# A change to a kernel

A Trainium2 kernel in Tile for eight cores. Each change is traced through the code before it is run; then its result is given, and at the end why.

## The inputs

From the reference program:

~~~python
D_MODEL = 1024
BATCH = 1
SEQ = 2048
DEPTH = 1
D_MIX = D_MODEL
SB_HEADS = 8
SB_HEAD_DIM = 64
SB_WIDTH = SB_HEADS * SB_HEAD_DIM
DF_HEADS = 4
DF_HEAD_DIM = 64
DF_V_DIM = 2 * DF_HEAD_DIM
DF_QK_WIDTH = DF_HEADS * 2 * DF_HEAD_DIM
DF_WIDTH = DF_HEADS * DF_V_DIM
IN_COLS = 4 * SB_WIDTH + 2 * DF_QK_WIDTH + 2 * DF_WIDTH
BLOCK_Q = 128
EPS = 1e-6
kernel_name = "hybrid_stickbreak_diffattn_adaln_block"
_drawn_inputs = setup_float32
def setup_float32(seed: int = 0) -> dict:
    key = jax.random.key(0)
    ks = jax.random.split(key, 16)
    f32 = jnp.float32
    d = D_MODEL
    return {
        "x": jax.random.normal(ks[0], (BATCH, SEQ, d), f32),
        "c": jax.random.normal(ks[1], (BATCH, d), f32),
        "norm_g": 1.0 + 0.02 * jax.random.normal(ks[2], (DEPTH, d), f32),
        "w_ada": 0.5 * d ** -0.5 * jax.random.normal(ks[3], (DEPTH, d, 3 * d), f32),
        "b_ada": 0.01 * jax.random.normal(ks[4], (DEPTH, 3 * d), f32),
        "w_in": d ** -0.5 * jax.random.normal(ks[5], (DEPTH, d, IN_COLS), f32),
        "q_norm_g": 1.0 + 0.02 * jax.random.normal(ks[6], (DEPTH, DF_HEAD_DIM), f32),
        "k_norm_g": 1.0 + 0.02 * jax.random.normal(ks[7], (DEPTH, DF_HEAD_DIM), f32),
        "lambda_q1": 0.1 * jax.random.normal(ks[8], (DEPTH, DF_HEAD_DIM), f32),
        "lambda_k1": 0.1 * jax.random.normal(ks[9], (DEPTH, DF_HEAD_DIM), f32),
        "lambda_q2": 0.1 * jax.random.normal(ks[10], (DEPTH, DF_HEAD_DIM), f32),
        "lambda_k2": 0.1 * jax.random.normal(ks[11], (DEPTH, DF_HEAD_DIM), f32),
        "subln_g": 1.0 + 0.02 * jax.random.normal(ks[12], (DEPTH, DF_V_DIM), f32),
        "w_out": D_MIX ** -0.5 * jax.random.normal(ks[13], (DEPTH, D_MIX, d), f32),
    }
def setup_float32(seed=0):
    import zlib
    import numpy as np
    out = dict(_drawn_inputs(seed))
    spreads = {}
    factors = {'norm_g': 6.337,
     'b_ada': 6.082,
     'q_norm_g': 8.0,
     'k_norm_g': 8.0,
     'lambda_q1': 5.718,
     'lambda_k1': 64.0,
     'lambda_q2': 64.0,
     'subln_g': 36.298,
     'lambda_k2': 8.0}
    for name, (base, spread) in spreads.items():
        noise = np.random.default_rng([zlib.crc32(name.encode()), seed]).standard_normal(out[name].shape)
        drawn = base * np.exp(spread * noise) if base else spread * noise
        out[name] = __import__('jax').numpy.asarray(drawn.astype(out[name].dtype))
    for name, factor in factors.items():
        out[name] = (out[name] * factor).astype(out[name].dtype)
    return out
def setup_inputs():
    return {k: jnp.asarray(v).astype(jnp.bfloat16) for k, v in setup_float32(0).items()}
~~~

## The kernel

This version passes the check below.

~~~python
import itertools
import math
import ml_dtypes
import numpy as np
import concourse.bass as bass
from concourse import mybir
from concourse.libnrt import TRN2_NUM_CORES_PER_NODE, PhysicalAddress, get_dma_mask_from_physical, logical_to_physical_core_id
AF = mybir.ActivationFunctionType
OP = mybir.AluOpType
AX = mybir.AxisListType
BF = mybir.dt.bfloat16
FH = mybir.dt.float16
F32 = mybir.dt.float32
ALL = ("core_a", "core_b", "hbm")
GROUPS = [list(range(8))]
NEG = -1.0e30
EPS = 1e-6
LAM_INIT = 0.8 - 0.6 * math.exp(0.0)
NW = 512
C_SQ, C_SK, C_DQ, C_DK, C_SV, C_SG, C_DG, C_DV = 0, 64, 128, 192, 256, 320, 384, 448
def input_shard_spec():
    return {"w_ada": (None, None, ALL), "b_ada": (None, ALL)}
def _tables():
    i = np.arange(128)
    r, c = i[:, None], i[None, :]
    ident = (r == c).astype(np.float32)
    m_gt = np.where(r > c, NEG, 0.0)
    m_lt = np.where(c > r, NEG, 0.0)
    zero = np.zeros((128, 128))
    bft = np.stack([ident, m_gt, zero, zero, zero, m_lt, np.where(r >= c, -NEG, 0.0)], 1).astype(ml_dtypes.bfloat16)
    before = (r < c).astype(np.float32)
    tri = (r >= c).astype(np.float32)
    dmat = (r == c - 1).astype(np.float32) - ident
    edge = ((r == 127) & (c == 0)).astype(np.float32)
    shift = (r == c - 1).astype(np.float32)
    cpat = np.where(c < 16, 1.0, np.where((c == 16) & (r == 127), 1.0, 0.0))
    fht = np.stack([ident, tri, 0.5 * dmat, 0.5 * edge, 0.5 * shift, cpat, before], 1).astype(np.float16)
    s = np.arange(2048)
    slope = np.stack([(2.0 ** (-2.0 * (core // 2 + 1))) * s for core in range(8)]).astype(np.float16)
    parity = np.array([[1.0 - core % 2, core % 2] for core in range(8)], np.float32)
    return bft, fht, slope, parity
def kernel(tc, ins, outs):
    nc = tc.nc
    out = outs[0]
    x, w_in, w_out, w_ada = ins["x"], ins["w_in"], ins["w_out"], ins["w_ada"]
    bft_np, fht_np, slope_np, par_np = _tables()
    bft_d = nc.inline_tensor(bft_np, name="tab_bf")
    fht_d = nc.inline_tensor(fht_np, name="tab_fh")
    slope_d = nc.inline_tensor(slope_np, name="tab_slope")
    par_d = nc.inline_tensor(par_np, name="tab_par")
    mm = nc.tensor.matmul
    ET = mybir.EngineType
    with (
        tc.sbuf_pool(name="const", bufs=1) as cp,
        tc.sbuf_pool(name="work", bufs=2) as wp,
        tc.sbuf_pool(name="work4", bufs=6) as wp4,
        tc.psum_pool(name="big", bufs=6) as pb,
        tc.psum_pool(name="acc", bufs=1) as pa,
        tc.manual_schedule(engines={ET.Activation, ET.PE, ET.DVE, ET.Pool}),
    ):
        pid = nc.sync.partition_id()
        pid2, pidm = pid // 2, pid % 2
        def big(dtype=F32, shape=(128, 512)):
            return pb.tile(list(shape), dtype, tag="big", name="big")
        pre = tc.sbuf_pool(name="pre", bufs=1)
        pp = pre.__enter__()
        bft = cp.tile([128, 7, 128], BF, name="bft")
        fht = cp.tile([128, 7, 128], FH, name="fht")
        xo = pp.tile([128, 2, 1024], BF, name="xo")
        wa = pp.tile([128, 8, 384], BF, name="wa")
        W = pp.tile([128, 8, NW], BF, name="W")
        cT = cp.tile([128, 8], BF, name="cT")
        ba = cp.tile([128, 3], BF, name="ba")
        ng = cp.tile([128, 8], BF, name="ng")
        w3 = w_in[0, :, :].rearrange("(k p) c -> p k c", p=128)
        def load_x(h, eng, p):
            for c in (2 * h, 2 * h + 1):
                eng.dma_start(out=xo[(c % 2) * 64 : (c % 2) * 64 + 64, h, :], in_=x[0, bass.ds(p * 64 + c * 512, 64), :])
        wa3 = w_ada[0, :, :].rearrange("(k p) c -> p k c", p=128)
        nc.scalar.dma_start(out=wa[:, 0:4, :], in_=wa3[:, 0:4, :])
        load_x(0, nc.sync, pid)
        nc.sync.dma_start(out=wa[:, 4:8, :], in_=wa3[:, 4:8, :])
        nc.scalar.dma_start(out=cT[:], in_=ins["c"][0, :].rearrange("(k p) -> p k", p=128), allow_slow_non_contiguous=True)
        nc.scalar.dma_start(out=ba[:], in_=ins["b_ada"][0, :].rearrange("(k p) -> p k", p=128), allow_slow_non_contiguous=True)
        nc.scalar.dma_start(out=fht[:, 0, :], in_=fht_d[:, 0, :])
        for c0, src in ((C_SQ, 0), (C_SK, 512), (C_DQ, 2048), (C_DK, 2560)):
            nc.sync.dma_start(out=W[:, :, c0 : c0 + 64], in_=w3[:, :, bass.ds(pid * 64 + src, 64)])
        nc.sync.dma_start(out=ng[:], in_=ins["norm_g"][0, :].rearrange("(k p) -> p k", p=128), allow_slow_non_contiguous=True)
        apid = nc.scalar.partition_id()
        apid2, apidm = apid // 2, apid % 2
        def second_loads():
            for t in (xo[0:1, 1, 0:1], xo[64:65, 1, 0:1], W[0:1, 0, 256:512], fht[0:1, 1, 0:1], bft[0:1, 0, 0:1]):
                nc.vector.memset(t, 0.0)
            load_x(1, nc.sync, pid)
            for c0, src in ((C_SV, 1024), (C_SG, 1536), (C_DV, 3072), (C_DG, 3584)):
                nc.sync.dma_start(out=W[:, :, c0 : c0 + 64], in_=w3[:, :, bass.ds(pid * 64 + src, 64)])
            nc.sync.dma_start(out=fht[:, 1:7, :], in_=fht_d[:, 1:7, :])
            nc.sync.dma_start(out=bft[:], in_=bft_d[:])
        QA = cp.tile([128, 2048], FH, name="QA")
        KA = cp.tile([128, 2048], FH, name="KA")
        qkT = cp.tile([128, 2, 2048], FH, name="qkT")
        qT, kT = qkT[:, 0, :], qkT[:, 1, :]
        phalf = cp.tile([128, 8], F32, name="phalf")
        nc.vector.memset(phalf[:], -0.5)
        warm = cp.tile([128, 1], F32, name="warm")
        nc.scalar.activation(warm[:], phalf[:, 0:1], AF.Square)
        gq = cp.tile([64, 2], BF, name="gq")
        nc.sync.dma_start(out=gq[:, 0:1], in_=ins["q_norm_g"][0, :].unsqueeze(1))
        nc.sync.dma_start(out=gq[:, 1:2], in_=ins["k_norm_g"][0, :].unsqueeze(1))
        lamv = cp.tile([128, 4, 64], BF, name="lamv")
        for i, n in enumerate(("lambda_q1", "lambda_k1", "lambda_q2", "lambda_k2")):
            nc.sync.dma_start(out=lamv[:, i, :], in_=ins[n][0:1, :].broadcast_to([128, 64]))
        for t in (KA, QA):
            nc.vector.memset(t[64:128, :], 0.0)
        Y = cp.tile([128, 16, NW], FH, name="Y")
        Vt = cp.tile([128, 16, 130], FH, name="Vt")
        nc.vector.memset(Vt[:, :, 128:130], 1.0)
        onf = cp.tile([128, 128], F32, name="onf")
        nc.vector.memset(onf[:], 1.0)
        nc.vector.memset(KA[96:97, :], 1.0)
        subg = cp.tile([128, 64], BF, name="subg")
        nc.sync.dma_start(out=subg[:], in_=ins["subln_g"][0:1, bass.ds(pidm * 64, 64)].broadcast_to([128, 64]))
        par = cp.tile([128, 2], F32, name="par")
        nc.sync.dma_start(out=par[:], in_=par_d[bass.ds(pid, 1), :].broadcast_to([128, 2]))
        ident, m_gt, p_ge = bft[:, 0, :], bft[:, 1, :], bft[:, 6, :]
        m_lt = bft[:, 2:6, :].rearrange("p a k -> p (a k)")
        identh, tri, dmat, edge, shift, cpat, before = (fht[:, i, :] for i in range(7))
        small = cp.tile([128, 3], F32, name="small")
        pm = big()
        for j in range(3):
            for k in range(8):
                mm(pm[:, j : j + 1], wa[:, k, j * 128 : (j + 1) * 128], cT[:, k : k + 1], start=k == 0, stop=k == 7)
        ss = cp.tile([128, 2], F32, name="ss")
        rr = cp.tile([128, 2], F32, name="rr")
        xs = pp.tile([128, 2, 1024], FH, name="xs")
        xTo = pp.tile([128, 4, 8, 64], FH, name="xTo")
        xT = [cp.tile([128, 8, 8, 64], FH, name=f"xT{c}") for c in range(4)]
        alls = cp.tile([128, 8, 3], F32, name="alls")
        ss2 = cp.tile([128, 2], F32, name="ss2")
        def prep_sq(h):
            sq = pp.tile([128, 1024], BF, name=f"sqx{h}")
            nc.scalar.activation(sq[:, 0:512], xo[:, h, 0:512], AF.Square, accum_out=ss[:, h : h + 1])
            nc.vector.scalar_tensor_tensor(sq[:, 512:], xo[:, h, 512:], 1.0, xo[:, h, 512:], OP.mult, OP.mult, accum_out=ss2[:, h : h + 1])
        def prep(h):
            nc.vector.tensor_tensor(ss[:, h : h + 1], ss[:, h : h + 1], ss2[:, h : h + 1], OP.add)
            nc.vector.tensor_scalar(ss[:, h : h + 1], ss[:, h : h + 1], 1.0 / 1024, EPS, OP.mult, OP.add)
            nc.gpsimd.tensor_tensor(rr[:, h : h + 1], ss[:, h : h + 1], phalf[:, 0:1], OP.pow)
        def prep_x(h):
            nc.vector.tensor_scalar_mul(xs[:, h, :], xo[:, h, :], rr[:, h : h + 1])
        def prep_t(h):
            for g, copy in ((0, nc.vector.tensor_copy), (4, nc.scalar.copy)):
                tp = big(FH, (128, 4, 128))
                for k in range(4):
                    nc.tensor.transpose(tp[:, k, :], xs[:, h, (g + k) * 128 : (g + k + 1) * 128], identh)
                copy(
                    xTo[:, 2 * h : 2 * h + 2, g : g + 4, :].rearrange("p t k s -> p k t s"),
                    tp[:].rearrange("p k (t s) -> p k t s", t=2),
                )
        ctx0 = tc.collective(replica_groups=GROUPS, shared_outs=[alls[:]] + [t[:] for t in xT], sems=6)
        cc = ctx0.__enter__()
        prep_sq(0)
        prep(0)
        prep_x(0)
        nc.vector.tensor_tensor(small[:], pm[:, 0:3], ba[:], OP.add)
        prep_t(0)
        idle = big()
        for k in range(6):
            mm(idle[:], identh, xs[:, 0, 0:512], start=True, stop=True)
        mod = cp.tile([128, 24], F32, name="mod")
        A = cp.tile([128, 8], F32, name="A")
        shb = pp.tile([128, 8, 128], FH, name="shb")
        Wp = cp.tile([128, 8, NW], FH, name="Wp")
        bias = cp.tile([128, NW], F32, name="bias")
        accn = [0]
        def acc_bank():
            accn[0] += 1
            return pa.tile([128, 512], F32, name="accA" if accn[0] % 2 else "accB")
        VG = (256, NW)
        bT = cp.tile([128, 1], F32, name="bT")
        def proj_sb(c, fill=(), half=None):
            ps = big()
            q0 = c * 512
            fill = list(fill)
            if half:
                fill = [lambda: None, half]
            for k in range(8):
                mm(ps[:], Wp[:, k, 0:128], xT[c][:, k, :, :].rearrange("p r s -> p (r s)"), start=k == 0, stop=k == 7)
                if k % 2 and fill:
                    fill.pop(0)()
            nc.scalar.activation(kT[0:64, q0 : q0 + 512], ps[64:128, :], AF.Identity, bias=bT[64:128, :])
            nc.scalar.activation(qT[0:64, q0 : q0 + 512], ps[0:64, :], AF.Identity, bias=bT[0:64, :], scale=0.125)
        def proj(b, part, fill=()):
            a, e = part
            c, i = b // 4, b % 4
            ps = acc_bank()
            fill = list(fill)
            for k in range(8):
                lt = xT[c][:, k, 2 * i : 2 * i + 2, :].rearrange("p r s -> p (r s)")
                mm(ps[:, 0 : e - a], lt, Wp[:, k, a:e], start=k == 0, stop=k == 7)
                if k % 2 and fill:
                    fill.pop(0)()
            nc.vector.tensor_tensor(Y[:, b, a:e], ps[:, 0 : e - a], bias[:, a:e], OP.add)
            for u in fill:
                u()
        def proj_d(c, hf, fill=()):
            ps = acc_bank()
            fill = list(fill)
            for i in range(2):
                for k in range(8):
                    lt = xT[c][:, k, 4 * hf + 2 * i : 4 * hf + 2 * i + 2, :].rearrange("p r s -> p (r s)")
                    mm(ps[:, i * 128 : i * 128 + 128], lt, Wp[:, k, C_DQ : C_DQ + 128], start=k == 0, stop=k == 7)
                    if k % 4 == 3 and fill:
                        fill.pop(0)()
            b = 4 * c + 2 * hf
            nc.vector.tensor_tensor(
                Y[:, b : b + 2, C_DQ : C_DQ + 128], ps[:, 0:256].rearrange("p (b d) -> p b d", b=2),
                bias[:, C_DQ : C_DQ + 128].unsqueeze(1).broadcast_to([128, 2, 128]), OP.add,
            )
            for u in fill:
                u()
        def fold_qk():
            pbias = big()
            for c0 in (C_DQ, C_DK):
                for k in range(8):
                    mm(pbias[:, c0 : c0 + 64], shb[:, k, :], W[:, k, c0 : c0 + 64], start=k == 0, stop=k == 7)
            for k in range(8):
                mm(pbias[:, 0:1], W[:, k, 0:128], shb[:, k, 0:1], start=k == 0, stop=k == 7)
            nc.vector.tensor_copy(bias[:, 128:256], pbias[:, 128:256])
            nc.vector.tensor_scalar_mul(bT[0:64, :], pbias[0:64, 0:1], 0.125)
            nc.vector.tensor_copy(bT[64:128, :], pbias[64:128, 0:1])
        def scale_qk():
            for k in range(8):
                nc.vector.tensor_scalar_mul(Wp[:, k, 0:256], W[:, k, 0:256], A[:, k : k + 1])
        def scale_vg():
            for k in range(8):
                nc.vector.tensor_scalar_mul(Wp[:, k, 256:NW], W[:, k, 256:NW], A[:, k : k + 1])
        def fold_vg():
            pbias = big()
            for c0 in (C_SV, C_SG, C_DV, C_DG):
                for k in range(8):
                    mm(pbias[:, c0 - 256 : c0 - 192], shb[:, k, :], W[:, k, c0 : c0 + 64], start=k == 0, stop=k == 7)
            nc.scalar.copy(bias[:, 256:NW], pbias[:, 0:256])
        ns, yns = {}, {}
        gqk = cp.tile([64, 1], F32, name="gqk")
        def norms_a(c, hf):
            yq = Y[:, 4 * c + 2 * hf : 4 * c + 2 * hf + 2, C_DQ : C_DQ + 128]
            if hf == 0:
                ns[c] = wp.tile([128, 8], F32, name="s2n")
            sq = wp.tile([128, 2, 128], F32, name="sqn")
            nc.vector.tensor_tensor(sq[:], yq, yq, OP.mult)
            s1 = wp.tile([128, 4], F32, name="s1n")
            nc.vector.tensor_reduce(s1[:], sq[:].rearrange("p b (j d) -> p (b j) d", j=2), AX.X, OP.add)
            nc.vector.tensor_scalar(s1[:], s1[:], 1.0 / 64, EPS, OP.mult, OP.add)
            nc.gpsimd.tensor_tensor(ns[c][:, 4 * hf : 4 * hf + 4], s1[:], phalf[:, 0:4], OP.pow)
        def norms_b(c):
            bs = slice(4 * c, 4 * c + 4)
            yn = yns[c] = wp.tile([128, 4, 2, 64], FH, name="yn")
            nc.vector.tensor_tensor(
                yn[:], Y[:, bs, C_DQ : C_DQ + 128].rearrange("p b (j d) -> p b j d", j=2),
                ns[c][:].rearrange("p (b j) -> p b j", j=2).unsqueeze(3).broadcast_to([128, 4, 2, 64]), OP.mult,
            )
        def transposes(c):
            q0 = c * 512
            yn = yns[c]
            tp = big(FH, (128, 4, 128))
            for i in range(4):
                nc.tensor.transpose(tp[:, i, :], yn[:, i, :, :].rearrange("p j d -> p (j d)"), identh)
            tpf = tp[:].rearrange("p a s -> p (a s)")
            nc.scalar.copy(KA[0:64, q0 : q0 + 512], tpf[64:128, :])
            nc.vector.tensor_scalar_mul(QA[0:64, q0 : q0 + 512], tpf[0:64, :], gqk[:])
        def gather(c):
            cc.remote_dma_broadcast_einops(xT[c][:], xTo[:, c, :, :], remote_sem=cc.sems[c], repeat="R p k s -> S p k R s")
        cc.remote_dma_broadcast_einops(alls[:], small[:], remote_sem=cc.sems[4], repeat="R p f -> S p R f")
        for k, sem in ((0, cc.sems[0]), (4, cc.sems[5])):
            cc.remote_dma_broadcast_einops(xT[0][:, k : k + 4], xTo[:, 0, k : k + 4, :], remote_sem=sem, repeat="R p k s -> S p k R s")
        cc.wait_inc(cc.sems[4], 16, acquire=[alls[:]])
        gather(1)
        for t in (qT, kT):
            nc.gpsimd.memset(t[64:128, :], 0.0)
        nc.gpsimd.memset(QA[64:65, :], 1.0)
        nc.sync.dma_start(out=KA[64:65, :], in_=slope_d[bass.ds(pid, 1), :])
        nc.vector.tensor_copy(mod[:].rearrange("p (r j) -> p r j", j=3), alls[:])
        second_loads()
        nc.vector.tensor_scalar_add(A[:], mod[:, 8:16], 1.0)
        nc.vector.tensor_tensor(A[:], A[:], ng[:], OP.mult)
        nc.scalar.copy(shb[:], mod[:, 0:8].unsqueeze(2).broadcast_to([128, 8, 128]))
        cc.wait_inc(cc.sems[0], 16, acquire=[xT[0][:, 0:4]])
        cc.wait_inc(cc.sems[5], 16, acquire=[xT[0][:, 4:8]])
        scale_qk()
        proj_sb(0, half=fold_qk)
        cc.wait_inc(cc.sems[1], 16, acquire=[xT[1][:]])
        proj_d(0, 0)
        proj_d(0, 1)
        prep_sq(1)
        nc.scalar.activation(warm[:], phalf[:, 0:1], AF.Softplus)
        prep(1)
        norms_a(0, 0)
        proj_d(1, 0)
        prep_x(1)
        proj_d(1, 1)
        norms_a(0, 1)
        nc.vector.scalar_tensor_tensor(gqk[:], gq[:, 0:1], 0.125, gq[:, 1:2], OP.mult, OP.mult)
        proj_sb(1)
        prep_t(1)
        gather(2)
        gather(3)
        scale_vg()
        fold_vg()
        norms_b(0)
        cc.wait_inc(cc.sems[2], 16, acquire=[xT[2][:]])
        cc.wait_inc(cc.sems[3], 16, acquire=[xT[3][:]])
        ctx0.__exit__(None, None, None)
        lp = cp.tile([128, 2, 64], F32, name="lp")
        ls = cp.tile([128, 2], F32, name="ls")
        subs = cp.tile([128, 64], F32, name="subs")
        def lam_sums():
            nc.vector.tensor_tensor(lp[:], lamv[:, 0::2, :], lamv[:, 1::2, :], OP.mult)
            nc.vector.tensor_reduce(ls[:], lp[:], AX.X, OP.add)
            nc.vector.tensor_scalar_min(ls[:], ls[:], 88.0)
            nc.vector.tensor_scalar_mul(subs[:], subg[:], 0.5 * (1.0 - LAM_INIT))
        le, lam, nlam, kap, fac, epsk, thr = (cp.tile([128, 2 - (n > 0)], F32, name=f"dc{n}") for n in range(7))
        def head_constants():
            nc.scalar.activation(le[:], ls[:], AF.Exp)
            v = nc.vector
            return [
                lambda: v.scalar_tensor_tensor(lam[:], le[:, 0:1], LAM_INIT, le[:, 1:2], OP.add, OP.subtract),
                lambda: v.tensor_scalar_mul(nlam[:], lam[:], -1.0),
                lambda: v.tensor_tensor(kap[:], lam[:], nlam[:], OP.max),
                lambda: v.tensor_scalar_max(kap[:], kap[:], 1.0),
                lambda: v.reciprocal(kap[:], kap[:]),
                lambda: v.scalar_tensor_tensor(fac[:], nlam[:], par[:, 1:2], par[:, 0:1], OP.mult, OP.add),
                lambda: v.tensor_tensor(fac[:], fac[:], kap[:], OP.mult),
                lambda: v.tensor_scalar(epsk[:], kap[:], kap[:], EPS, OP.mult, OP.mult),
                lambda: v.tensor_scalar_mul(thr[:], kap[:], 2.0**60),
                lambda: v.tensor_scalar_max(epsk[:], epsk[:], 1.0e-30),
                lambda: v.tensor_scalar(thr[:], thr[:], thr[:], 2.0, OP.mult, OP.mult),
            ]
        pre.__exit__(None, None, None)
        late = tc.sbuf_pool(name="late", bufs=1, reuse_waits="tile")
        lp_ = late.__enter__()
        wr = lp_.tile([128, 8, 512], BF, name="wr")
        xr = cp.tile([128, 4, 512], BF, name="xr")
        def late_loads():
            nc.scalar.dma_start(out=wr[:], in_=w_out[0, :, :].rearrange("(k p) c -> p k c", p=128)[:, :, bass.ds(apidm * 512, 512)])
            for c in range(4):
                nc.scalar.dma_start(out=xr[:, c, :], in_=x[0, bass.ds(apid2 * 128 + c * 512, 128), bass.ds(apidm * 512, 512)])
        dv = cp.tile([128, 16, 64], FH, name="dv")
        Gs = [cp.tile([128, 4, 128], FH, name=f"Gs{i}") for i in range(2)]
        send = [lp_.tile([128, 4, 2, 256], FH, name=f"send{i}") for i in range(2)]
        sd_f = {c: send[c % 2][:].rearrange("p j t f -> p (j t f)") for c in (2, 3)}
        send_d = {c: t[:, 0:1536].rearrange("p (j t f) -> p j t f", t=2, f=192) for c, t in sd_f.items()}
        send_s = {c: t[:, 1536:2048].rearrange("p (j t f) -> p j t f", t=2, f=64) for c, t in sd_f.items()}
        sps = [cp.tile([128, 1280 + 2048 * c], FH, name=f"sp{c}") for c in range(4)]
        recv = [xT[2 + c // 2][:, 4 * (c % 2) : 4 * (c % 2) + 4, :, :].rearrange("p a k s -> p (a k s)").rearrange("p (r f) -> p r f", f=256) for c in range(4)]
        recv_f = {c: recv[c].rearrange("p r f -> p (r f)") for c in (2, 3)}
        recv_d = {c: t[:, 0:1536].rearrange("p (r f) -> p r f", f=192) for c, t in recv_f.items()}
        recv_s = [t[:, 1536:2048].rearrange("p (r f) -> p r f", f=64) for t in (recv_f[3], recv_f[2])]
        recv_s.insert(1, cp.tile([128, 8, 64], FH, name="recv_s")[:])
        slots = [xT[0][:].rearrange("p r k s -> p (r k s)"), qkT[:].rearrange("p a s -> p (a s)")]
        slots += [Wp[:].rearrange("p k c -> p (k c)"), xT[1][:].rearrange("p r k s -> p (r k s)")]
        full = [t.rearrange("p (r f) -> p r f", r=8).bitcast(BF) for t in slots]
        vals = [xT[0], cp.tile([128, 8, 8, 64], FH, name="vals")]
        def sp_view(c, i):
            f = max(0, i - 4 * c)
            base = i * 512 if f == 0 else 4 * c * 512 + sum(512 - 128 * g for g in range(f))
            return sps[c][:, base : base + 512 - 128 * f], f
        def vdiff(c):
            pd = big()
            for i in range(4):
                b = 4 * c + i
                o = pd[:, i * 64 : i * 64 + 64]
                mm(o, dmat, Y[:, b, C_SV : C_SV + 64], start=True, stop=b == 0)
                if b > 0:
                    mm(o, edge, Y[:, b - 1, C_SV : C_SV + 64], start=False, stop=True)
            nc.scalar.copy(dv[:, 4 * c : 4 * c + 4, :], pd[:, 0:256].rearrange("p (b d) -> p b d", d=64))
        def scores(c, i, lhs, rhs, kk, mask):
            f = max(0, i - 4 * c)
            ps = big()
            masked = mask is not None and i >= 4 * c
            mm(ps[:, 128 * f : 512], lhs[0:kk, i * 128 : i * 128 + 128], rhs[0:kk, c * 512 + 128 * f : c * 512 + 512], start=True, stop=not masked)
            if masked:
                mm(ps[:, 128 * f : 128 * f + 128], ident, mask, start=False, stop=True)
            return ps, f
        def sp_unit(c, i):
            ps, f = scores(c, i, kT, qT, 128, None)
            sp = sp_view(c, i)[0]
            nc.scalar.activation(sp, ps[:, 128 * f : 512], AF.Softplus)
            if i >= 4 * c:
                nc.gpsimd.tensor_tensor(sp[:, 0:128], sp[:, 0:128], before, OP.mult)
        def max_units(c):
            mx = wp.tile([128, 4, 4], F32, name="mx")
            units = []
            def unit(i, t):
                b = 4 * c + i
                nk = (b + 1) * 128
                s0 = t * 512
                w = min(512, nk - s0)
                last = s0 + w == nk
                ps = big()
                mm(ps[:, 0:w], QA[0:96, b * 128 : b * 128 + 128], KA[0:96, s0 : s0 + w], start=True, stop=True)
                if last:
                    sc = wp.tile([128, 512], BF, name="sc", bufs=1)
                    nc.vector.tensor_tensor_reduce(sc[:, 0:w], ps[:, 0:w], m_lt[:, 512 - w : 512], 1.0, -3.0e38, OP.add, OP.max, mx[:, i, t : t + 1])
                else:
                    nc.vector.tensor_reduce(mx[:, i, t : t + 1], ps[:, 0:w], AX.X, OP.max)
            negm = wp.tile([128, 4], FH, name="negm")
            def fin_a():
                m1 = wp.tile([128, 4], F32, name="m1")
                nc.vector.tensor_reduce(m1[:], mx[:, :, 0 : c + 1], AX.X, OP.max)
                nc.vector.tensor_scalar_mul(negm[:], m1[:], -1.0)
            def fin_b():
                pr = big()
                for i in range(4):
                    mm(pr[:, i * 128 : i * 128 + 128], negm[:, i : i + 1].broadcast_to([128, 128]), identh, start=True, stop=True)
                nc.scalar.copy(QA[96:97, c * 512 : c * 512 + 512], pr[96:97, :])
            for i in range(4):
                for t in range(c + 1):
                    units.append(lambda i=i, t=t: unit(i, t))
            return units, fin_a, fin_b
        def fill_units(c):
            sp = [lambda i=i: sp_unit(c, i) for i in range(4 * c + 3, -1, -1)]
            mxu, fin_a, fin_b = max_units(c)
            carry = lambda: (after(1, carry_a, c), after(2, carry_b, c))
            fin = lambda: (fin_a(), after(1, fin_b))
            return sp, mxu, carry, (fin if c < 2 else (fin_a, fin_b))
        def mix_units(a, b):
            return [u for p in itertools.zip_longest(a, b) for u in p if u]
        Wo = lp_.tile([128, 8, 512], FH, name="Wo")
        dg = lp_.tile([128, 4, 128], F32, name="dg")
        gb = lp_.tile([128, 512], F32, name="gb")
        def gate_a():
            gsel = cp.tile([128, 4], F32, name="gsel")
            nc.vector.tensor_scalar_mul(gsel[:], mod[:, 16:20], par[:, 0:1])
            nc.vector.scalar_tensor_tensor(gsel[:], mod[:, 20:24], par[:, 1:2], gsel[:], OP.mult, OP.add)
            for k in range(4):
                nc.vector.tensor_scalar_mul(dg[:, k, :], ident, gsel[:, k : k + 1])
        def gate_b():
            pg = big()
            for k in range(4):
                mm(pg[:, k * 128 : k * 128 + 128], onf[:], dg[:, k, :], start=True, stop=True)
            nc.scalar.copy(gb[:], pg[:])
        def gate_c(k):
            nc.gpsimd.tensor_tensor(Wo[:, k, :], wr[:, k, :], gb[:], OP.mult)
        def run(n):
            for u in queue[:n]:
                u()
            del queue[:n]
        carries = {}
        def carry_a(c):
            pr = big()
            for j in range(4):
                n = 4 * c + j + 1
                for i in range(n):
                    spv, f = sp_view(c, i)
                    mm(pr[:, j * 16 : j * 16 + n], spv[:, (j - f) * 128 : (j - f + 1) * 128], cpat[:, 16 - i : 16 - i + n], start=i == 0, stop=i == n - 1)
            w = 16 * c + 10
            rT = carries[c] = wp.tile([128, 58], FH, name="rT")
            pv = pr[:, 0:64].rearrange("p (j i) -> p i j", j=4)
            nc.vector.tensor_scalar_min(rT[:, 0 : w - 6].rearrange("p (i j) -> p i j", j=4), pv[:, 0 : 4 * c + 1, :], 60000.0)
            for f, o in ((1, w - 6), (2, w - 3), (3, w - 1)):
                nc.vector.tensor_scalar_min(rT[:, o : o + 4 - f], pv[:, 4 * c + f, f:4], 60000.0)
        def carry_b(c):
            w = 16 * c + 10
            tp = big(FH, (128, 128))
            nc.tensor.transpose(tp[0:w, :], carries[c][:, 0:w], identh)
            cr = wp.tile([58, 128], FH, name="cr")
            nc.vector.tensor_copy(cr[0:w, :], tp[0:w, :])
            nc.sync.dma_start(out=sps[c][127:128, :], in_=cr[0:w, :])
        queue, deferred = [], []
        def step(b, part, n=0):
            if part == "S":
                proj_sb(b, queue[:n])
            elif part in (0, 1):
                proj_d(b, part, queue[:n])
            else:
                proj(b, part, queue[:n])
            del queue[:n]
            for wait, u in list(deferred):
                if wait == 0:
                    u()
            deferred[:] = [(wait - 1, u) for wait, u in deferred if wait]
        def after(n, fn, *args):
            deferred.append((n, lambda: fn(*args)))
        def share_values(b0, cc, sem):
            h = b0 // 8
            vh = send[h][:].rearrange("p j t f -> p (j t f)")[:, 0:512]
            rv = vals[h][:].rearrange("p k r s -> p (k r s)").rearrange("p (r f) -> p r f", r=8)
            nc.vector.tensor_copy(vh.rearrange("p (b d) -> p b d", d=64), Y[:, b0 : b0 + 8, C_DV : C_DV + 64])
            inc = cc.remote_dma_broadcast_einops(rv, vh, remote_sem=sem, repeat="R p f -> S p R f")
            cc.wait_inc(sem, inc, acquire=[rv])
            for t in range(2):
                nc.sync.dma_start(
                    out=Vt[:, b0 : b0 + 8, t * 64 : t * 64 + 64],
                    in_=rv[:, bass.ds(pid2 * 2 + t, 1), :].rearrange("p o (b d) -> p (o b) d", d=64),
                )
        def share_first():
            with tc.collective(replica_groups=GROUPS, shared_outs=[vals[0][:]], sems=1) as cc:
                share_values(0, cc, cc.sems[0])
        sp0, mx0, carry0, fin0 = fill_units(0)
        sp1, mx1, carry1, fin1 = fill_units(1)
        queue.extend([sp0[0], lambda: transposes(0)] + sp0[1:] + mx0[:2])
        queue.extend([sp1[0], mx0[2], sp1[1], mx0[3], lambda: transposes(1), carry0, fin0])
        queue.extend(mix_units(sp1[2:], mx1[:4]) + [carry1])
        step(0, VG, 1)
        norms_a(1, 0)
        step(1, VG, 3)
        norms_a(1, 1)
        step(2, VG, 3)
        norms_b(1)
        step(3, VG, 3)
        after(0, vdiff, 0)
        late_loads()
        step(2, 0, 2)
        norms_a(2, 0)
        step(2, 1, 2)
        norms_a(2, 1)
        step(2, "S", 3)
        sp2, mx2, carry2, fin2 = fill_units(2)
        queue.extend(mix_units(sp2, mx1[4:]) + [carry2, fin1])
        step(4, VG, 3)
        norms_b(2)
        step(3, 0, 3)
        norms_a(3, 0)
        transposes(2)
        step(3, 1, 3)
        norms_a(3, 1)
        step(3, "S", 3)
        sp3, mx3, carry3, fin3 = fill_units(3)
        consts = []
        mx = mx2 + [fin2[0]] + mx3[:8]
        mxu = mx3[8:] + [fin3[0], fin3[1]]
        for j in range(16):
            queue.extend([sp3[j]] + mx[j * 5 // 4 : (j + 1) * 5 // 4])
        queue.extend([lambda: consts.extend(head_constants())] + mx[20:])
        step(5, VG, 4)
        gate_a()
        step(6, VG, 4)
        norms_b(3)
        step(7, VG, 4)
        gate_b()
        after(0, vdiff, 1)
        after(0, share_first)
        for k in range(8):
            after(k + 1, gate_c, k)
        step(8, VG, 4)
        transposes(3)
        for b in (9, 10, 11):
            step(b, VG, 4)
        after(0, vdiff, 2)
        lam_sums()
        for b in range(12, 16):
            step(b, VG, 4)
        lasts = [full[3]] + [full[3][:, :, h * 256 : h * 256 + 256] for h in range(2)]
        bufs = recv[0:2] + [recv_d[2], recv_d[3]] + recv_s + full[0:3] + [lasts[0][:, 0:4, :]] + [d[:, 4:8, :] for d in lasts[1:]] + [vals[1][:]]
        ctx1 = tc.collective(replica_groups=GROUPS, shared_outs=bufs, sems=14)
        cc = ctx1.__enter__()
        s_recv, s_full, s_vals = cc.sems[0:7], cc.sems[7:13], cc.sems[13]
        share_values(8, cc, s_vals)
        run(len(queue))
        while deferred:
            wait, u = deferred.pop(0)
            u()
        def gates(c):
            bs = slice(4 * c, 4 * c + 4)
            e = wp.tile([128, 4, 128], F32, name="e", bufs=1)
            nc.scalar.activation(e[:], Y[:, bs, C_SG : C_SG + 128], AF.Tanh, scale=0.5)
            nc.vector.scalar_tensor_tensor(Gs[c % 2][:], e[:], 1.0, Y[:, bs, C_SG : C_SG + 128], OP.add, OP.mult)
            dst = send_d[c][:, :, :, 128:192] if c > 1 else send[c % 2][:, :, :, 192:256]
            nc.gpsimd.tensor_tensor(
                dst, Gs[c % 2][:, :, 64:128].unsqueeze(2).broadcast_to([128, 4, 2, 64]),
                subs[:].unsqueeze(1).unsqueeze(1).broadcast_to([128, 4, 2, 64]), OP.mult,
            )
        def stage_a(kind, c, i):
            if kind == "d":
                psd, f = scores(c, i, KA, QA, 97, m_gt)
                P = wp4.tile([128, 512], FH, name="P")
                nc.scalar.activation(P[:, 128 * f : 512], psd[:, 128 * f : 512], AF.Exp)
                return P, f
            if kind == "t":
                h, ks = i
                pc = big()
                for e, k in enumerate(ks):
                    spv, f = sp_view(c, k)
                    j = max(2 * h, f)
                    o, w, diag = e * 256 + (j - 2 * h) * 128, (2 * h + 2 - j) * 128, k - 4 * c >= 2 * h
                    if e == 0:
                        lo = o
                    mm(pc[:, o : o + w], tri, spv[:, (j - f) * 128 : (j - f) * 128 + w], start=True, stop=not diag)
                    if diag:
                        mm(pc[:, o : o + 128], ident, p_ge, start=False, stop=True)
                Wt = wp4.tile([128, 512], FH, name="Wt")
                nc.scalar.activation(Wt[:, lo:512], pc[:, lo:512], AF.Exp, scale=-1.0)
                return Wt, 0
            spv, f = sp_view(c, i)
            pc = big()
            diag = i >= 4 * c
            mm(pc[:, 128 * f : 512], tri, spv, start=True, stop=not diag)
            if diag:
                mm(pc[:, 128 * f : 128 * f + 128], ident, p_ge, start=False, stop=True)
            Wt = wp4.tile([128, 512], FH, name="Wt")
            nc.scalar.activation(Wt[:, 128 * f : 512], pc[:, 128 * f : 512], AF.Exp, scale=-1.0)
            return Wt, f
        accs = {}
        def stage_b(kind, c, i, res):
            P, f = res
            if kind == "d" and i == 4 * c + 3:
                accs["A"] = pa.tile([128, 512], F32, name="accA")
                accs["B"] = pa.tile([128, 512], F32, name="accB")
                accs["sA"] = accs["sB"] = False
            accA, accB = accs["A"], accs["B"]
            def acc_mm(bank, o, lhsT, rhs):
                st = not accs["s" + bank]
                accs["s" + bank] = True
                mm(o, lhsT, rhs, start=st, stop=False, skip_group_check=True)
            if kind == "d":
                for j in range(f, 4):
                    o = accB[:, j * 129 : j * 129 + 129] if j < 3 else accA[:, 256:385]
                    acc_mm("B" if j < 3 else "A", o, P[:, j * 128 : j * 128 + 128], Vt[:, i, 0:129])
                return
            if kind == "t":
                h, ks = i
                bank = "BA"[h]
                if ks[0] == 4 * c + 2 * h + 1:
                    accs[bank] = pa.tile([128, 512], F32, name="acc" + bank)
                    accs["s" + bank] = False
                    acc = accs[bank]
                    for j in (2 * h, 2 * h + 1):
                        b = 4 * c + j
                        acc_mm(bank, acc[:, j * 64 : j * 64 + 64], shift, Y[:, b, C_SV : C_SV + 64])
                        acc_mm(bank, acc[:, j * 64 : j * 64 + 64], edge, Y[:, b - 1, C_SV : C_SV + 64])
                acc = accs[bank]
                for e, k in enumerate(ks):
                    for j in range(max(2 * h, k - 4 * c), 2 * h + 2):
                        o = e * 256 + (j - 2 * h) * 128
                        acc_mm(bank, acc[:, j * 64 : j * 64 + 64], P[:, o : o + 128], dv[:, k, :])
                return
            if i == 4 * c + 3:
                for j in range(4):
                    b = 4 * c + j
                    acc_mm("A", accA[:, j * 64 : j * 64 + 64], shift, Y[:, b, C_SV : C_SV + 64])
                    if b > 0:
                        acc_mm("A", accA[:, j * 64 : j * 64 + 64], edge, Y[:, b - 1, C_SV : C_SV + 64])
            for j in range(f, 4):
                acc_mm("A", accA[:, j * 64 : j * 64 + 64], P[:, j * 128 : j * 128 + 128], dv[:, i, :])
        def exchange(rv, sd, sem):
            inc = cc.remote_dma_broadcast_einops(rv, sd.rearrange("p j t f -> p (j t) f"), remote_sem=s_recv[sem], rearrange="R p S f -> S p R f")
            cc.wait_inc(s_recv[sem], inc, acquire=[rv])
        def finalize_d(c, dst, aA, aB):
            rs = wp.tile([128, 4], F32, name="rs")
            nc.vector.reciprocal(rs[:, 0:3], aB.rearrange("p (b d) -> p b d", d=129)[:, :, 128])
            nc.vector.reciprocal(rs[:, 3:4], aA[:, 128:129])
            nc.vector.tensor_scalar_mul(rs[:], rs[:], fac[:])
            for j in range(4):
                src = (aB[:, j * 129 : j * 129 + 128] if j < 3 else aA[:, 0:128]).unsqueeze(1).broadcast_to([128, 2, 128])
                nc.vector.tensor_scalar_mul(dst[:, j, :, :], src, rs[:, j : j + 1])
        def finalize_s(c, dst, aA):
            nc.gpsimd.tensor_tensor(
                dst, aA.rearrange("p (b d) -> p b d", d=64).unsqueeze(2).broadcast_to([128, 4, 2, 64]),
                Gs[c % 2][:, :, 0:64].unsqueeze(2).broadcast_to([128, 4, 2, 64]), OP.mult,
            )
        def finalize(c):
            sd = send[c % 2]
            aS = wp.tile([128, 772], F32, name="aS", bufs=1)
            nc.vector.tensor_copy(aS[:, 0:385], accs["A"][:, 0:385])
            nc.scalar.copy(aS[:, 385:772], accs["B"][:, 0:387])
            finalize_d(c, sd[:, :, :, 64:192], aS[:, 256:385], aS[:, 385:772])
            finalize_s(c, sd[:, :, :, 0:64], aS[:, 0:256])
            exchange(recv[c], sd[:], c)
        def last_d(c):
            aS = wp.tile([128, 772], F32, name="aS", bufs=1)
            nc.vector.tensor_copy(aS[:, 256:385], accs["A"][:, 256:385])
            aB = accs["B"][:, 0:387]
            if c == 3:
                nc.scalar.copy(aS[:, 385:772], aB)
                aB = aS[:, 385:772]
            finalize_d(c, send_d[c][:, :, :, 0:128], aS[:, 256:385], aB)
            exchange(recv_d[c], send_d[c], c)
        def last_s(c, h=0):
            js = slice(2 * h, 2 * h + 2) if c == 3 else slice(0, 4)
            n = js.stop - js.start
            acc = accs["BA"[h] if c == 3 else "A"]
            nc.vector.tensor_tensor(
                send_s[c][:, js], acc[:, js.start * 64 : js.stop * 64].rearrange("p (b d) -> p b d", d=64).unsqueeze(2).broadcast_to([128, n, 2, 64]),
                Gs[c % 2][:, js, 0:64].unsqueeze(2).broadcast_to([128, n, 2, 64]), OP.mult,
            )
            slot = h if c == 3 else 2
            exchange(recv_s[slot], send_s[c], 4 + slot)
        fins = [{} for _ in range(4)]
        def finish_norm(c):
            fin = fins[c]
            if c == 2:
                write(1, nc.scalar)
            if c > 1:
                ro = recv_d[c].rearrange("p (h j) f -> p h j f", j=2)
                rg = ro[:, :, :, 128:192]
            else:
                rv = recv[c].rearrange("p (h j) f -> p h j f", j=2)
                ro, rg = rv[:, :, :, 64:192], rv[:, :, :, 192:256]
                sbm = fin["sbm"] = wp.tile([128, 8, 64], FH, name="sbm", bufs=1)
                nc.vector.tensor_copy(sbm[:], recv[c][:, :, 0:64])
            o = wp.tile([128, 4, 128], F32, name="o", bufs=1)
            (nc.gpsimd if c < 1 else nc.vector).tensor_tensor(o[:], ro[:, :, 0, 0:128], ro[:, :, 1, 0:128], OP.add)
            fin["x"] = (o, rg)
        def finish_sq(c):
            fin = fins[c]
            o, rg = fin["x"]
            sq = wp.tile([128, 4, 128], F32, name="sq", bufs=1)
            s1 = wp.tile([128, 4], F32, name="s1")
            for i in range(4):
                nc.vector.scalar_tensor_tensor(sq[:, i, :], o[:, i, :], 1.0 / 128, o[:, i, :], OP.mult, OP.mult, accum_out=s1[:, i : i + 1])
            fin["x"] = (o, s1, rg)
        def finish_norm2(c):
            fin = fins[c]
            o, s1, rg = fin["x"]
            s2 = wp.tile([128, 4], F32, name="s2")
            nc.vector.tensor_scalar_add(s2[:], s1[:], epsk[:])
            s3 = wp.tile([128, 4], F32, name="s3")
            nc.gpsimd.tensor_tensor(s3[:], s2[:], phalf[:, 0:4], OP.pow)
            fin["y"] = (o, s1, s3, rg)
        def finish_mix(c):
            fin = fins[c]
            o, s1, s3, rg = fin["y"]
            nc.vector.scalar_tensor_tensor(s3[:], s1[:], thr[:], s3[:], OP.is_lt, OP.mult)
            mix = wp.tile([128, 4, 128], BF, name="mix", bufs=1)
            for i in range(4):
                nc.vector.scalar_tensor_tensor(
                    mix[:, i, :].rearrange("p (j d) -> p j d", j=2), o[:, i, :].rearrange("p (j d) -> p j d", j=2),
                    s3[:, i : i + 1], rg[:, i, :, :], OP.mult, OP.mult,
                )
            fin["mix"] = mix
        def finish_sb(c, h=0):
            fin = fins[c]
            tp = big(FH, (128, 4, 128))
            for i in range(4):
                sb = recv_s[h if c == 3 else 2] if c > 1 else fin["sbm"]
                nc.tensor.transpose(tp[:, i, :], sb[:, 2 * i : 2 * i + 2, :].rearrange("p j d -> p (j d)"), identh)
            mixT = wp.tile([128, 4, 128], FH, name="mixT", bufs=2)
            if h:
                nc.vector.tensor_copy(mixT[:, 0:2, :], tp[:, 0:2, :])
                nc.scalar.copy(mixT[:, 2:4, :], tp[:, 2:4, :])
            else:
                nc.vector.tensor_copy(mixT[:], tp[:])
            fin["T"] = mixT
        def finish_df(c):
            fin = fins[c]
            mix = fin["mix"]
            tpb = big(BF, (128, 4, 128))
            for i in range(4):
                nc.tensor.transpose(tpb[:, i, :], mix[:, i, :], ident)
            mixTb = wp.tile([128, 4, 128], BF, name="mixTb", bufs=1)
            nc.vector.tensor_copy(mixTb[:], tpb[:])
            fin["Tb"] = mixTb
        def out_sb(c, ks=range(4)):
            fin = fins[c]
            if ks[0] == 0:
                fin["po"] = big()
            for k in ks:
                mm(fin["po"][:], fin["T"][:, k, :], Wo[:, k, :], start=k == 0, stop=c > 1 and k == 3)
        def out_df(c):
            fin = fins[c]
            if c > 1:
                fin["po"] = big()
            for k in range(4):
                mm(fin["po"][:], fin["Tb"][:, k, :], Wo[:, k + 4, :], start=c > 1 and k == 0, stop=k == 3)
            if c > 1:
                xd = fin["xd"] = cp.tile([128, 512], F32, name=f"xd{c}")
                nc.vector.tensor_tensor(xd[:], fin["po"][:], xr[:, c, :], OP.add)
        node = TRN2_NUM_CORES_PER_NODE
        def route(arm):
            first = arm.logical % node - arm.logical % 8
            phys = [logical_to_physical_core_id(first + r, arm.node_id_4, trn_type="TRN2") for r in range(8)]
            masks = [get_dma_mask_from_physical(p, phys[0]) for p in phys]
            return arm.logical % 8, PhysicalAddress.from_phys(phys[0]), masks
        def to_rank0(pieces, ranks=range(8)):
            for arm in tc.SwitchCoreId([ET.Pool], n=4 * node):
                rank, pa, masks = route(arm)
                if rank in ranks:
                    for d, src, sem in pieces:
                        cc.remote_dma(d[:, rank, :], src, remote_sem=sem, pid=pa.pnc, routing_id=pa.rid, dma_engine_mask=masks[rank])
                for d, _, sem in pieces:
                    if rank == 0:
                        cc.wait_inc(sem, sum(masks[r].bit_count() for r in ranks), acquire=[d[:, ranks[0] : ranks[-1] + 1, :]])
        def last_a():
            fin = fins[3]
            res = wp.tile([128, 512], BF, name="res")
            nc.vector.tensor_tensor(res[:], fin["po"][:], fin["xd"][:], OP.add)
            to_rank0([(lasts[0], res[:], s_full[3])], range(4))
            nc.sync.dma_start(
                out=out[0, 1536:1792, :].rearrange("(j p) m -> p j m", p=128),
                in_=lasts[0][:, 0:4, :].rearrange("p (j t) f -> p j (t f)", t=2),
            )
        def last_b():
            fin = fins[3]
            pieces = []
            for h in range(2):
                cs = slice(h * 256, h * 256 + 256)
                po = big()
                for k in range(4):
                    mm(po[:, 0:256], fin["T"][:, k, :], Wo[:, k, cs], start=k == 0, stop=k == 3)
                res = wp.tile([128, 256], BF, name="resh")
                nc.vector.tensor_tensor(res[:], po[:, 0:256], fin["xd"][:, cs], OP.add)
                pieces.append((lasts[1 + h], res[:], s_full[4 + h]))
            to_rank0(pieces, range(4, 8))
            for h, d in enumerate(lasts[1:]):
                for t, eng in enumerate((nc.sync, nc.scalar)):
                    c0 = t * 512 + h * 256
                    eng.dma_start(
                        out=out[0, 1792:2048, c0 : c0 + 256].rearrange("(j p) f -> p j f", p=128),
                        in_=d[:, 4:8, :].rearrange("p (j t) f -> p j t f", t=2)[:, :, t, :],
                    )
        def finish_out(c):
            fin = fins[c]
            po = fin["po"]
            res = wp.tile([128, 512], BF, name="res")
            add = fin["xd"][:] if c > 1 else xr[:, c, :]
            nc.vector.tensor_tensor(res[:], po[:], add, OP.add)
            to_rank0([(full[c], res[:], s_full[c])])
            write(c)
        def write(c, eng=nc.sync):
            fl = full[c]
            eng.dma_start(
                out=out[0, c * 512 : c * 512 + 512, :].rearrange("(j p) m -> p j m", p=128),
                in_=fl.rearrange("p (j t) f -> p j (t f)", t=2),
            )
        order = [(k, c, i) for c in range(2) for i in range(4 * c + 3, -1, -1) for k in "ds"]
        order += [(k, c, i) for k, c in (("d", 3), ("d", 2), ("s", 2)) for i in range(4 * c + 3, -1, -1)]
        order += [("t", 3, (h, (i, i - 1))) for h in range(2) for i in range(13 + 2 * h, 0, -2)]
        LA = 4
        pend, later = {}, {}
        def at(m, fn, *args):
            later.setdefault(m, []).append(lambda: fn(*args))
        for n in range(len(order) + LA):
            if n < len(order):
                k, c, i = order[n]
                if mxu and n >= 4 and n % 2 == 0:
                    mxu.pop(0)()
                if n == 9:
                    fin2[1]()
                if n == 8:
                    carry_a(3)
                if n == 13:
                    carry_b(3)
                if n == 44:
                    vdiff(3)
                pend[n] = stage_a(k, c, i)
                for fn in consts[:2]:
                    fn()
                del consts[:2]
                if k == "d" and c < 2 and i == 4 * c + 1:
                    gates(c)
                if n in (30, 36):
                    gates(2 + (n == 36))
            m = n - LA
            if m >= 0:
                k, c, i = order[m]
                stage_b(k, c, i, pend.pop(m))
                if c < 2 and i == 0 and k == "s":
                    finalize(c)
                    steps = ((9, 11, 11, 12, 16, 18, 22, 23, 24), (12, 12, 12, 13, 16, 19, 22, 24, 25))[c]
                    fns = (finish_norm, finish_sq, finish_norm2, finish_sb, out_sb, finish_mix, finish_df, out_df, finish_out)
                    for t, fn in zip(steps, fns):
                        at(m + t, fn, c)
                if c > 1 and i == 0 and k == "d":
                    last_d(c)
                    steps = ((12, 12, 12, 16, 19, 20), (11, 11, 11, 15, 18, 20))[c - 2]
                    for t, fn in zip(steps, (finish_norm, finish_sq, finish_norm2, finish_mix, finish_df, out_df)):
                        at(m + t, fn, c)
                if k == "s" and c == 2 and i == 0:
                    last_s(2)
                    at(m + 9, finish_sb, 2)
                    for u in range(4):
                        at(m + 10 + u, out_sb, 2, (u,))
                    at(m + 14, finish_out, 2)
                if k == "t" and i[1][1] == 0:
                    last_s(3, i[0])
                for fn in later.pop(m, []):
                    fn()
        assert not later
        finish_sb(3)
        out_sb(3)
        last_a()
        finish_sb(3, 1)
        last_b()
        ctx1.__exit__(None, None, None)
        late.__exit__(None, None, None)
~~~

## The check

Each version is built for the chip and then run in the instruction-level simulator with its race detector on. The run must end, and the outputs must be finite and agree with the reference within bounds. A version can fail by a data race, a semaphore race, a deadlock, NaN or inf, wrong values, a read of memory that it has not written, or a refusal by the build. The simulator fills memory that was never written with NaN and refuses most reads of bytes that still belong to an earlier tile. Tile gives a tile its slot at its first write; tiles of one tag take their slots in the order in which the code first writes them, while other ready work may be reordered; a deadlock over slots is found when the kernel is built.

## Change 1, to the kernel above

~~~diff
--- before.py
+++ after.py
@@ -527,11 +527,10 @@
         step(3, "S", 3)
         sp3, mx3, carry3, fin3 = fill_units(3)
         consts = []
-        mx = mx2 + [fin2[0]] + mx3[:8]
-        mxu = mx3[8:] + [fin3[0], fin3[1]]
-        for j in range(16):
-            queue.extend([sp3[j]] + mx[j * 5 // 4 : (j + 1) * 5 // 4])
-        queue.extend([lambda: consts.extend(head_constants())] + mx[20:])
+        for j in range(0, 16, 2):
+            queue.extend(sp3[j : j + 2] + mx2[j // 2 : j // 2 + 1])
+        queue.extend([lambda: consts.extend(head_constants())] + mx2[8:] + [fin2[0]])
+        mxu = mx3 + [fin3[0], lambda: None, fin3[1]]
         step(5, VG, 4)
         gate_a()
         step(6, VG, 4)
@@ -670,7 +669,7 @@
             aS = wp.tile([128, 772], F32, name="aS", bufs=1)
             nc.vector.tensor_copy(aS[:, 256:385], accs["A"][:, 256:385])
             aB = accs["B"][:, 0:387]
-            if c == 3:
+            if c == 2:
                 nc.scalar.copy(aS[:, 385:772], aB)
                 aB = aS[:, 385:772]
             finalize_d(c, send_d[c][:, :, :, 0:128], aS[:, 256:385], aB)
@@ -688,8 +687,6 @@
         fins = [{} for _ in range(4)]
         def finish_norm(c):
             fin = fins[c]
-            if c == 2:
-                write(1, nc.scalar)
             if c > 1:
                 ro = recv_d[c].rearrange("p (h j) f -> p h j f", j=2)
                 rg = ro[:, :, :, 128:192]
@@ -823,7 +820,7 @@
                 in_=fl.rearrange("p (j t) f -> p j (t f)", t=2),
             )
         order = [(k, c, i) for c in range(2) for i in range(4 * c + 3, -1, -1) for k in "ds"]
-        order += [(k, c, i) for k, c in (("d", 3), ("d", 2), ("s", 2)) for i in range(4 * c + 3, -1, -1)]
+        order += [(k, c, i) for k, c in (("d", 2), ("d", 3), ("s", 2)) for i in range(4 * c + 3, -1, -1)]
         order += [("t", 3, (h, (i, i - 1))) for h in range(2) for i in range(13 + 2 * h, 0, -2)]
         LA = 4
         pend, later = {}, {}
@@ -832,7 +829,7 @@
         for n in range(len(order) + LA):
             if n < len(order):
                 k, c, i = order[n]
-                if mxu and n >= 4 and n % 2 == 0:
+                if mxu and n >= 6 and (n % 2 == 0 or n > 24):
                     mxu.pop(0)()
                 if n == 9:
                     fin2[1]()
@@ -848,8 +845,8 @@
                 del consts[:2]
                 if k == "d" and c < 2 and i == 4 * c + 1:
                     gates(c)
-                if n in (30, 36):
-                    gates(2 + (n == 36))
+                if n in (28, 42):
+                    gates(2 + (n == 42))
             m = n - LA
             if m >= 0:
                 k, c, i = order[m]
@@ -862,7 +859,7 @@
                         at(m + t, fn, c)
                 if c > 1 and i == 0 and k == "d":
                     last_d(c)
-                    steps = ((12, 12, 12, 16, 19, 20), (11, 11, 11, 15, 18, 20))[c - 2]
+                    steps = ((11, 11, 11, 15, 18, 20), (12, 12, 12, 16, 19, 20))[c - 2]
                     for t, fn in zip(steps, (finish_norm, finish_sq, finish_norm2, finish_mix, finish_df, out_df)):
                         at(m + t, fn, c)
                 if k == "s" and c == 2 and i == 0:
@@ -870,12 +867,12 @@
                     at(m + 9, finish_sb, 2)
                     for u in range(4):
                         at(m + 10 + u, out_sb, 2, (u,))
-                    at(m + 14, finish_out, 2)
                 if k == "t" and i[1][1] == 0:
                     last_s(3, i[0])
                 for fn in later.pop(m, []):
                     fn()
         assert not later
+        finish_out(2)
         finish_sb(3)
         out_sb(3)
         last_a()
~~~

### Trace

**Step 1. The hunks, in order.**
- Queue build: `mx2` units are interleaved with `sp3` in pairs; all 16 `mx3` units move to `mxu`, followed by `fin3[0]`, a no-op and `fin3[1]`. Touches `QA`, `KA`, tags `mx`, `negm`, `sc`, `big`, and the place of `head_constants`.
- `last_d`: the ACT copy of `accs["B"]` into `aS` is for c = 2, no longer for c = 3.
- `finish_norm`: `write(1, nc.scalar)` is removed.
- `order`: d2 comes before d3; s2 now follows d3. Touches `accA`, `accB`.
- `mxu` pop condition: from n = 6, every n past 24.
- `gates(2)` and `gates(3)` move from n = 30, 36 to 28, 42. Touches `Gs`, `send_d`.
- `steps` tuples for c = 2 and c = 3 are swapped.
- `finish_out(2)` moves from the loop to just after it.

**Step 2. Queue count: does `head_constants` run before `lam_sums`?** `head_constants` emits `activation(le[:], ls[:], AF.Exp)`, and `ls` is written only in `lam_sums()`, called between steps 11 and 12.
- Initial queue: 7 + 7 + 11 = 25. Steps 0 to 3 take 1+3+3+3 = 10, then 2+2+3 = 7, leaving 8.
- Added: 16 mixed, `carry2`, `fin1`, making 26. Steps take 3+3+3+3 = 12, leaving 14.
- New extension: 16 `sp3` + 8 `mx2` = 24, the constants lambda, 4 more `mx2`, `fin2[0]`: 30, so 44 in all.
- Steps 5 to 15 are eleven calls of 4: 44. The queue is empty at `run(len(queue))`.

The constants lambda is entry 14 + 25 = 39. Entries 1 to 28 go by step 11, so 39 falls in step 14, after `lam_sums()`. `ls` is written first. The list `consts` then holds 11 items, drained two per n by n = 5; `fac` is first read at m = 7 (n = 11).

**Step 3. Inputs of the queued units.** `sp3[0]` (i = 15) reads `kT` and `qT` for c = 3, written by `step(3, "S", 3)` before the extension. The first `mx2` unit is entry 17, in step 9; `transposes(2)` came before `step(3, 1, 3)`. `mx3` reads `QA` of c = 3, written by `transposes(3)` after step 8, and runs only in the loop. `carry2` is entry 13, in step 8, with every `sp2` unit ahead of it. `carry_a(3)` at n = 8 finds all of `sp3` emitted.

**Step 4. Is row 96 of `QA` filled before each d stage?** `mxu` has 16 + 3 = 19 entries. Even n from 6 to 24 pops 10; n = 25 to 33 pops 9. So the last max unit is at n = 30, `fin3[0]` at 31, the no-op at 32, `fin3[1]` at 33.

The new order has indices 0–23 for c < 2, 24–35 d2, 36–51 d3, 52–63 s2, 64–78 t. `stage_a` of d3 begins at n = 36, after `nc.scalar.copy(QA[96:97, ...])` at n = 33. For d2, `fin2[0]` is the final queue entry and `fin2[1]` runs at n = 9, ahead of n = 24. Max units read `QA[0:96, ...]`, so row 96 does not disturb them. `mx` and `negm` have two slots: c = 3 takes those of c = 1, whose `fin1` was entry 14 and whose deferred `fin_b` is long past. Row 96 is ready in both cases.

**Step 5. Accumulators after the swap: does s2 add onto stale sums?** `stage_b` for d allocates `accA` and `accB` at i = 4c+3, at m = 24 and m = 36. `last_d(2)` at m = 35 reads both, ahead of the new tiles in program order; the DVE copy and the ACT copy fill `aS[:, 256:772]`, exactly what `finalize_d` reads.

For d3, i = 15 gives f = 3, so the first matmul into A has `st` True. The Trainium skill's PSUM page states that `first_mm` clears the bits over the whole 2 KiB bank of the written quadrants; M = 128 writes all four. Columns 0:256 of A thus have clear bits. At m = 52, s2 fetches `accs["A"]`, now d3's tile, with `sA` already True, so its first write goes without start: it overwrites columns whose bits are clear, then accumulates. Columns 256:385 are disjoint. `last_s(2)` reads `accs["A"]` at m = 63, the same tile. The sums are right.

**Step 6. Does the direct PSUM read for c = 3 survive?** At m = 51, `aB = accs["B"][:, 0:387]` feeds `reciprocal` and `tensor_scalar_mul` on VectorE, one PSUM tensor input each, scalars in SBUF: legal. s2 writes only A. The next `accB` tile is t's, h = 0, at m = 64 with one buffer, so its first write must await the release after those reads. For h = 1 the new `accA` is first written at m = 71, after `last_s(2)` at 63. PE waits here only on DVE work earlier in the code, so no cycle forms.

**Step 7. Gates and send buffers.** `gates(2)` at n = 28 writes `Gs[0]` and `send[0]`; their former users `finalize_s(0)` and exchange 0 were emitted at m = 7. Its results are read by exchange d2 at m = 35 (n = 39) and `last_s(2)`. `gates(3)` at n = 42 writes `Gs[1]` and `send[1]`, last used at m = 23, and precedes m = 51 (n = 55). `send_d` and `send_s` split at column 1536. How the collective tracks the end of a source read is not in the printed lines; the distance for `send[0]` shrinks by two stages only.

**Step 8. Swapped step tuples and one-buffer tags.** Chunk 1 (m = 23): norm 35, mix 42, df 45, out_df 47, out 48. Chunk 2 (m = 35): norm 46, mix 50, df 53, out_df 55. Chunk 3 (m = 51): norm 63, mix 67, df 70, out_df 71.
- `o`: chunk 1's last read is at 42, chunk 2's write at 46, chunk 3's at 63.
- `mix`: read at 45, rewritten at 50; read at 53, rewritten at 67.
- `mixTb`: read at 47, rewritten at 53; then read at 55, rewritten at 70.

Reads always come first. All are at most 78, and `out_sb(2)` ends at 76, so `assert not later` holds. `fin["x"]` is rewritten per chunk, without crossing.

**Step 9. Is output chunk 1 still written?** `finish_out(c)` ends in `write(c)`, reached for c = 1 at m = 48 after the wait in `to_rank0`. The removed call stored the same rows again, and carried no wait of its own. Nothing is lost.

**Step 10. `finish_out(2)` after the loop.** `out_sb(2)` opens its `big` tile at m = 73, having used `T` from 72; it now stays live past m = 78. One of six slots is held; remaining allocations before its read are the `stage_a` at n = 78, so PE cannot starve. `xd` exists from m = 55. The Pool work follows `last_s(3, 1)`, in one order on every core, with distinct semaphores: `s_recv[5]` and `s_full[2]`. No wait precedes its own sends.

**Step 11. Earlier remote writes into `recv_d[2]`.** They land in `xT[3]`, last read by projections 12 to 15, emitted before `ctx1.__enter__()` declares that buffer shared. Exchange d2 moves from m = 51 to 35, still after exchanges 0 and 1. `recv_d[2]`, `recv_d[3]` and the `recv_s` views are disjoint, so order between chunks does not matter.

**Step 12. Weighing.** No fault was followed to a failure. The riskiest new access is s2 accumulating into d3's `accA`; it is closed by `accs["s" + bank] = True` after d3's bank-wide start, with columns 0:256 untouched since. Next is `ls`, closed by entry 39 falling after `lam_sums()`. The forecast is that the version passes, the residual risk lying in cross-core orderings that the printed lines do not show.

Verdict before the run: it passes the check (chance of passing: 88 in 100).

### Result

The version passed the check.

## Why change 1 passed

A near version failed with a data race:

~~~text
concourse.bass_interp.WorkerRaceCondition: Worker process crashed during simulation: 1 (exit code 1)
Worker 1 raised bass_rust.RaceCondition: Multi-core race on qkT_140: prior op issued by core 0, current op issued by core 2 (detected on core 0)
WRITE(qkT_140) without proper synchronization with prior op READ(qkT_140) that updates DMAHW3_88 to 96, but this WRITE only waited on DMAHW3_88 >= 80. The prior op is SDMA packets on HWDGE queue of Activation (qActDynamicHW) engines 0,1,2,3,4,5,6,7,8,9,10,11,12,13,14,15 (#9 on engine 0).
[cut]
~~~

From that version to this one:

~~~diff
--- before.py
+++ after.py
@@ -688,6 +688,4 @@
         def finish_norm(c):
             fin = fins[c]
-            if c == 2:
-                write(1, nc.scalar)
             if c > 1:
                 ro = recv_d[c].rearrange("p (h j) f -> p h j f", j=2)
~~~

The place most likely to break is the removed `write(1, nc.scalar)` in `finish_norm`. It reads `full[1]`, a view of `qkT`, on the Activation queue.

With d2 ahead of d3, `last_d(2)` falls at m = 35 and `finish_norm(2)` at 35 + 11 = 46. `finish_out(1)` comes at 23 + 25 = 48, and only there does `to_rank0` send into `full[1]` and announce the arrival with `cc.wait_inc`. A call at 46 would read core 0's `qkT` before that declaration, so nothing would make it wait. Core 2's remote write into `qkT` would not wait for that read either.

The near version's message shows this: core 0 READs `qkT_140` on `qActDynamicHW`, reaching 96, while core 2's WRITE waited only for `DMAHW3_88 >= 80`. The message names no source line, but in the printed code that call is the only DMA on the Activation queue that reads `qkT`, and the sends of `finish_out(1)` are the only remote writes into it.

In the first kernel d2 ran after d3: `last_d(2)` at m = 51 and `finish_norm(2)` at 63, after 48. There the call came after the `acquire=` and merely stored the rows a second time.

Here the only read left is `write(c)` inside `finish_out`, after `to_rank0`. The deciding rule is that `cc.wait_inc` by default executes nothing and only declares a coming count: this core's later reads and writes of the buffers in `acquire=` wait for it, its earlier ones do not.

On a chip. No chip run of this version is shown, and a pass in the simulator leaves that open.

The trace in hindsight. The forecast was right. Step 9 came nearest: it found that `finish_out(1)` at m = 48 still writes the rows after the wait. It asked only whether the removal loses output. It did not place the removed call in the new order, at m = 46 before 48, so it missed that the removal is what keeps the swap free of a race. Step 12 ranked `accA` and `ls` as riskiest instead.

Its counts hold when recounted: the queue of 44, entry 39, the 19 pops ending at n = 33, the slot times, and 48 and 76.

Step 7 left the tracking of source reads to lines not printed; the result settles that doubt, and step 12's on cross-core order, for the simulator only.

To carry over. When a change reorders work around a remote exchange, recompute where each read of the receiving buffer now falls. A read inside the open collective that moves ahead of the `wait_inc` naming its buffer in `acquire=` is no longer ordered by that `wait_inc` with the peers' writes and can race with them, even if it was a harmless repeat before.
